# A change to a kernel

A Trainium2 kernel in raw Bass. Each change is traced through the code before it is run; then its result is given, and at the end why.

## The inputs

From the reference program:

~~~python
D_MODEL = 1024
BATCH = 1
SEQ = 512
DEPTH = 2
DEC_BATCH = 8
DEC_SEQ = 1
PAST_LEN = 2048
PAGE_SIZE = 128
N_A_LAYERS = DEPTH // 2
N_B_LAYERS = DEPTH - N_A_LAYERS
D_FF = 2816
HG_HEADS = 8
HG_DK = D_MODEL // HG_HEADS
HG_DV = D_MODEL // HG_HEADS
HG_CHUNK = 64
MLA_HEADS = 8
QK_NOPE = 128
QK_ROPE = 64
V_HEAD = 128
KV_RANK = 256
Q_RANK = 384
ROPE_THETA = 10000.0
Q_BLOCK = 128
EPS = 1e-6
SM_SCALE = (QK_NOPE + QK_ROPE) ** -0.5
kernel_name = 'hgrn2_mla_yoco_macaron_step'
_drawn_inputs = setup_inputs
def setup_inputs(seed: int = 0) -> dict:
    key = jax.random.key(seed)
    ks = iter(jax.random.split(key, 40))
    D = D_MODEL
    n_pages = PAST_LEN // PAGE_SIZE
    n_pool = (DEC_BATCH * n_pages * 5) // 4
    def nrm(shape, scale):
        return scale * jax.random.normal(next(ks), shape, jnp.float32)
    def gain(shape):
        return 1.0 + nrm(shape, 0.02)
    page_table = jax.random.permutation(next(ks), n_pool)[: DEC_BATCH * n_pages]
    page_table = page_table.reshape(DEC_BATCH, n_pages).astype(jnp.int32)
    return {
        'x_prompt': nrm((BATCH, SEQ, D), 1.0),
        'x_sample': nrm((DEC_BATCH, DEC_SEQ, D), 1.0),
        'c_prompt': nrm((BATCH, D), 1.0),
        'c_sample': nrm((DEC_BATCH, D), 1.0),
        'state_hgrn': nrm((N_A_LAYERS, DEC_BATCH, HG_HEADS, HG_DK, HG_DV), 0.5),
        'cache_ckv': nrm((n_pool, PAGE_SIZE, KV_RANK), 1.0),
        'cache_krope': nrm((n_pool, PAGE_SIZE, QK_ROPE), 1.0),
        'page_table': page_table,
        'w_ada': nrm((DEPTH, D, 9 * D), 0.5 * D ** -0.5),
        'b_ada': nrm((DEPTH, 9 * D), 0.02),
        'g_norm': gain((DEPTH, 3, D)),
        'w_ffn_gu': nrm((DEPTH, 2, D, 2 * D_FF), D ** -0.5),
        'w_ffn_down': nrm((DEPTH, 2, D_FF, D), D_FF ** -0.5),
        'hg_w_in': nrm((N_A_LAYERS, D, 4 * D), D ** -0.5),
        'hg_lb': nrm((N_A_LAYERS + 1, D), 0.5),
        'hg_g_out': gain((N_A_LAYERS, D)),
        'hg_w_out': nrm((N_A_LAYERS, D, D), D ** -0.5),
        'kv_w_ada': nrm((D, 2 * D), 0.5 * D ** -0.5),
        'kv_b_ada': nrm((2 * D,), 0.02),
        'kv_g_norm': gain((D,)),
        'kv_w_down': nrm((D, KV_RANK + QK_ROPE), D ** -0.5),
        'kv_g_latent': gain((KV_RANK,)),
        'kv_w_uk': nrm((KV_RANK, MLA_HEADS, QK_NOPE), KV_RANK ** -0.5),
        'kv_w_uv': nrm((KV_RANK, MLA_HEADS, V_HEAD), KV_RANK ** -0.5),
        'q_w_down': nrm((N_B_LAYERS, D, Q_RANK), D ** -0.5),
        'q_g_norm': gain((N_B_LAYERS, Q_RANK)),
        'q_w_up': nrm((N_B_LAYERS, Q_RANK, MLA_HEADS, QK_NOPE + QK_ROPE), Q_RANK ** -0.5),
        'attn_w_out': nrm((N_B_LAYERS, MLA_HEADS * V_HEAD, D), (MLA_HEADS * V_HEAD) ** -0.5),
        'g_final': gain((D,)),
    }
def setup_inputs(seed=0):
    import zlib
    import numpy as np
    out = dict(_drawn_inputs(seed))
    spreads = {}
    factors = {'cache_ckv': 5.157,
     'cache_krope': 8.0,
     'g_norm': 3.114,
     'hg_g_out': 8.0,
     'kv_g_norm': 8.438,
     'kv_g_latent': 8.012,
     'q_g_norm': 8.0,
     'g_final': 2.732,
     'kv_b_ada': 2.759}
    for name, (base, spread) in spreads.items():
        noise = np.random.default_rng([zlib.crc32(name.encode()), seed]).standard_normal(out[name].shape)
        drawn = base * np.exp(spread * noise) if base else spread * noise
        out[name] = __import__('jax').numpy.asarray(drawn.astype(out[name].dtype))
    for name, factor in factors.items():
        out[name] = (out[name] * factor).astype(out[name].dtype)
    return out
~~~

## The kernel

This version passes the check below. Parts that the changes do not touch are left out, as marked.

~~~python
from contextlib import ExitStack, contextmanager
import concourse.bass as bass
from concourse import mybir
F32 = mybir.dt.float32
F32R = mybir.dt.float32r
U32 = mybir.dt.uint32
I32 = mybir.dt.int32
ALU = mybir.AluOpType
ACT = mybir.ActivationFunctionType
AX_X = mybir.AxisListType.X
P = 128
D = 1024
KD = D // P
NP = 512
NS = 8
NT = NP + NS
HT = NT // 2
# ... lines 18 to 23 left out
RK = KV // P
RQ = 384
QK = RQ // P
ROPE = 64
# ... lines 28 to 30 left out
SEQS = 1 + NS
# ... lines 32 to 37 left out
ADA_W = 256
ADA_L = 9 * D // ADA_W
C_L0, C_KV, C_L1 = 0, 72, 88
NMOD = 160
# ... lines 42 to 44 left out
K_ID, K_ROT, K_CAUS, K_COMB, K_NEW, K_END = 0, 128, 256, 384, 400, 464
# ... lines 46 to 61 left out
    def add(self, key, by=1):
        self.n[key] = self.n.get(key, 0) + by
    def at(self, key, extra=0, times=1):
        v = self.n.get(key, 0) * times + extra
        if self.i is not None and self.per.get(key, 0):
            return self.i * (self.per[key] * times) + v
        return v
# ... lines 69 to 74 left out
        before = dict(self.n)
# ... lines 76 to 84 left out
def hgrn_events(project):
    t = (lambda a, n: [("tiles", a, n)]) if project else (lambda a, n: [])
    ada = (lambda j: [("ada", j, 0)]) if project else (lambda j: [])
    comb = (lambda j: [("comb", j, 0)]) if project else (lambda j: [])
    g = lambda kind, j=0: [(kind, j, 0)]
    return (g("vt") + t(0, 3) + g("level", 0) + t(3, 3) + g("level", 1) + t(6, 3) + g("level", 2) + t(9, 3)
            + g("level", 3) + t(12, 2) + g("outer", 0) + t(14, 2) + ada(0) + g("level", 4) + t(16, 2) + comb(0)
            + g("level", 5) + t(18, 2) + g("outer", 1) + t(20, 2) + g("level", 6) + t(22, 2) + g("level", 7)
# ... lines 93 to 99 stand in the diff
    with ctx:
        at = [(nc.sbuf_base + 63) // 64 * 64]
        def place(name, shape, dt=F32, where=None):
            words = 1
            for s in shape[1:]:
                words *= s
            off = at[0] if where is None else where
            if where is None:
                at[0] += (4 * words + 63) // 64 * 64
            return nc.alloc_sbuf_tensor_at(name, list(shape), dt, offset=off)
# ... lines 110 to 118 left out
        def sem(name):
            return ctx.enter_context(nc.semaphore(name))
        x = place("x", [P, KD, NT])
        hn_hi = place("hn_hi", [P, KD, NT], F32R)
        hn_lo = place("hn_lo", [P, KD, NT], F32R)
# ... lines 124 to 126 left out
        mods = place("mods", [P, NMOD, SEQS])
        bias = place("bias", [P, NMOD])
        vec = place("vec", [P, NVEC])
        amod = place("amod", [P, KD, SEQS])
# ... lines 131 to 136 left out
        comb = cst[0:2 * SEQS, K_COMB:K_COMB + SEQS]
        newmask = cst[0:H, K_NEW:K_NEW + 64]
        ident_r = place("ident_r", [P, P], F32R)
        ones = place("ones", [P, P])
        eps = place("eps", [P, 1])
# ... lines 142 to 147 stand in the diff
        lmask = place("lmask", [P, 8, P], U32, tabs)
        lat = at[0]
        ck_hi = place("ck_hi", [P, RK, NT], F32R)
        ck_lo = place("ck_lo", [P, RK, NT], F32R)
        kr2 = place("kr2", [P, NT])
# ... lines 153 to 158 left out
        sq = place("sq", [P, 2, NT])
        root = place("root", [P, NT])
        rstd = place("rstd", [P, NT])
        tn = place("tn", [P, 2, NT])
        tt = place("tt", [P, 2, NT])
# ... lines 164 to 198 left out
        pair = [ps[:, 2 * b:2 * b + 2, 0:HT] for b in range(3)]
        def two(ap):
            return ap.rearrange("p (h n) -> p h n", h=2)
# ... lines 202 to 208 left out
        slot_used = sem("slot_multiplied")
# ... lines 210 to 215 left out
        x_placed = sem("x_placed")
        rows_copied = sem("ada_rows_copied")
# ... lines 218 to 223 stand in the diff
        tn_done = sem("normed_chunk")
        aff_done = sem("modulated_chunk")
        hn_done = sem("hn_chunk_split")
        gate_done = sem("gate_chunk_multiplied")
        gate_read = sem("gate_chunk_read")
        up_read = sem("up_chunk_read")
        hid_done = sem("hidden_chunk_split")
        res_done = sem("residual_chunk_multiplied")
        x_upd = sem("x_chunk_updated")
        proj_mid = sem("first_chunk_of_slot_multiplied")
# ... lines 234 to 249 left out
        z_read = sem("latent_chunk_read")
        z_done = sem("latent_chunk_multiplied")
# ... lines 252 to 306 left out
        def _(sp):
# ... lines 308 to 338 left out
            def ffn(l, j, ada=None):
                for m0, mn, kn in ((0, MFA, MFA // 2), (MFA, MFB, MFB // 2)):
                    if ada is not None:
                        view, first = ada
# ... lines 343 to 415 left out
        def _(pool):
# ... lines 417 to 485 left out
        def _(pe):
            T = Tally()
            def split():
                pe.wait_ge(split_done, T.at("slot", 1))
            def slabs(kn, width):
                b = T.n.get("slot", 0) % RAW
                return (w_hi[:, b, 0:kn * width].rearrange("p (k n) -> p k n", k=kn),
                        w_lo[b][:, 0:kn * width].rearrange("p (k n) -> p k n", k=kn))
            def tile(out, wh, wl, xh, xl, start, stop):
                for t in range(2):
                    c = slice(t * HT, (t + 1) * HT)
                    pe.matmul(out[:, t, :], wh, xh[:, c], start=start, stop=False)
                    pe.matmul(out[:, t, :], wh, xl[:, c], start=False, stop=False)
                    mm = pe.matmul(out[:, t, :], wl, xh[:, c], start=False, stop=stop)
                return mm
            def chunk(out, hi, lo, col, xh, xl, kn, fresh=False):
                for k in range(kn):
                    if fresh:
                        pe.wait_ge(hn_done, T.at("hn", k + 1))
                    mm = tile(out, hi[:, k, col:col + P], lo[:, k, col:col + P], xh[:, k, :], xl[:, k, :],
                              k == 0, k == kn - 1)
                return mm
            def ada():
                hi, lo = slabs(KD, ADA_W)
# ... lines 510 to 540 left out
            def sum_squares(n, out=2):
                for c in range(n):
                    pe.wait_ge(sq_done, T.at("sq", c + 1))
                    for t in range(2):
                        mm = pe.matmul(pair[out][:, t, :], ones[:], sq[:, c % 2, t * HT:(t + 1) * HT],
                                       start=(c == 0), stop=(c == n - 1))
# ... lines 547 to 563 stand in the diff
                with T.loop(pe, 2, {"slot": 4, "res": 4}):
                    for q in range(2):
                        for s in range(2):
                            hi, lo = slabs(kn, 256)
                            split()
                            for m in range(2):
                                if s == 0:
                                    pe.wait_ge(x_upd, T.at("res", m + 1))
                                for k in range(kn):
                                    c = slice(m * P, (m + 1) * P)
                                    mm = tile(pair[m], hi[:, k, c], lo[:, k, c], hid_hi[:, s * kn + k, :],
                                              hid_lo[:, s * kn + k, :], s == 0 and k == 0, s == 1 and k == kn - 1)
                                if s == 1 and m == 0:
                                    mm.then_inc(res_done, 1)
                            mm.then_inc(slot_used, 1)
                            T.add("slot")
                        T.add("res", 2)
            def ffn(with_ada):
                for half, mn in ((0, MFA), (1, MFB)):
                    pe.wait_ge(x_upd, T.at("res", 2))
# ... lines 584 to 599 left out
                    down(mn // 2)
                if with_ada:
                    ada_comb()
            def out_projection(fresh):
# ... lines 604 to 615 stand in the diff
                def att():
                    b = T.n.get("att", 0) % 2
                    pe.wait_ge(att_read[b], T.at(f"att{b}", 1))
                    T.add("att")
# ... lines 620 to 626 stand in the diff
                            if k == 0:
                                if c == 0:
                                    split()
                                    if not first:
                                        pe.wait_ge(i_read, T.at("proj"))
                                elif c == 1:
                                    if not first:
                                        pe.wait_ge(g_read, T.at("proj"))
                                elif c == 2:
                                    split()
# ... lines 637 to 644 stand in the diff
                            if k == 7:
                                mm.then_inc(slot_used if c % 2 else proj_mid, 1)
                                if c % 2:
# ... lines 648 to 655 stand in the diff
                        ada_comb()
                    elif kind == "vt":
# ... lines 658 to 710 left out
            def hgrn_norm():
# ... lines 712 to 724 left out
                pe.wait_ge(root_done, T.at("root"))
# ... lines 726 to 733 left out
            for c in range(KD):
                if c >= 4:
                    pe.wait_ge(x_placed, c - 3)
# ... lines 737 to 740 left out
                mm = pe.transpose(ps[:, 7, c * NS:(c + 1) * NS], xs[:, c * P:(c + 1) * P], ident[0:NS, 0:NS])
            mm.then_inc(x_t, 1)
# ... lines 743 to 751 stand in the diff
                for q in range(2):
                    hgrn_step(hgrn_events(True), q, False)
            hgrn_step(hgrn_events(True), 0, False)
# ... lines 755 to 768 stand in the diff
            pe.wait_ge(z_read, 1)
            chunk(pair[0], hi, lo, 0, hn_hi, hn_lo, KD).then_inc(slot_used, 1)
            T.add("slot")
            pe.wait_ge(z_read, 2)
            sum_squares(RK, 1)
            pe.wait_ge(z_read, 3)
            for t in range(2):
                mm = pe.matmul(pair[0][:, t, :], rot, zr[:, t * HT:(t + 1) * HT], start=True, stop=True)
            mm.then_inc(z_done, 1)
            pe.wait_ge(lat_done, 1)
            pe.wait_ge(rope_done, 1)
            for t in range(5):
                b = 6 + t % 2
                if t >= 2:
                    pe.wait_ge(nat_read, t - 1)
                s, n = (slice(t * P, (t + 1) * P), P) if t < 4 else (slice(NP, NT), NS)
# ... lines 785 to 803 stand in the diff
            pe.wait_ge(lat_done, 2)
            for hp in range(4):
                hi, lo = slabs(QK, 384)
                split()
                if hp:
                    pe.wait_ge(o_read, 2 * hp - 1)
                chunk(pair[0], hi, lo, 0, qc_hi, qc_lo, QK).then_inc(q_done, 1)
                if hp:
                    pe.wait_ge(o_read, 2 * hp)
                chunk(pair[1], hi, lo, P, qc_hi, qc_lo, QK).then_inc(q_done, 1)
                pe.wait_ge(q_copied, 6 * hp + 1)
                chunk(pair[0], hi, lo, 2 * P, qc_hi, qc_lo, QK).then_inc(slot_used, 1)
# ... lines 816 to 820 left out
                hi, lo = slabs(RK, 256)
# ... lines 822 to 853 left out
                hi, lo = slabs(RK, 256)
# ... lines 855 to 956 left out
            hi, lo = slabs(RK, D)
            for h in range(H):
                o = ps[:, 0, h * NS:(h + 1) * NS]
                for r in range(RK):
                    wh, wl = hi[:, r, h * P:(h + 1) * P], lo[:, r, h * P:(h + 1) * P]
                    pe.matmul(o, wh, ol_hi[:, r, :, h], start=(r == 0), stop=False)
                    pe.matmul(o, wh, ol_lo[:, r, :, h], start=False, stop=False)
                    mm = pe.matmul(o, wl, ol_hi[:, r, :, h], start=False, stop=(r == 1))
            mm.then_inc(slot_used, 1)
# ... lines 966 to 974 stand in the diff
                for half in range(2):
                    w = 2 * t + half
# ... lines 977 to 982 left out
        def _(act):
# ... lines 984 to 1014 left out
            def squares(n, source):
                for c in range(n):
                    src = source(c)
                    if T.n.get("sq", 0) + c >= 2:
                        act.wait_ge(stats_done, T.at("sq", c - 1))
                    act.activation(sq[:, c % 2, :], src, ACT.Square).then_inc(sq_done, 1)
                T.add("sq", n)
            def take_root(n, out=2):
                act.wait_ge(stats_done, T.at("sq"))
                act.activation(two(root[:]), pair[out], ACT.Sqrt, scale=1.0 / (n * P), bias=eps[:, 0:1]
                               ).then_inc(root_done, 1)
            def x_chunk(first):
                def source(c):
                    if first:
                        act.wait_ge(x_placed, KD + 1)
                    else:
# ... lines 1031 to 1045 stand in the diff
                split_hi()
                act.wait_ge(gate_done, T.at("up", 1))
                if T.n.get("up", 0) >= 2:
                    act.wait_ge(up_read, T.at("up"))
                act.activation(two(sg[:, T.n.get("up", 0) % 2, :]), pair[0], ACT.Silu).then_inc(gate_read, 1)
                T.add("up")
                T.add("slot")
            def ffn(with_ada):
                for half, mn in ((0, MFA), (1, MFB)):
# ... lines 1055 to 1059 left out
                    if with_ada:
                        with T.loop(act, (mn - 4) // 2, {"slot": 4, "split": 4, "up": 2, "ada": 2}):
                            for q in range(2):
                                hidden()
                                ada()
                        for m in range(2):
                            hidden()
                            ada()
                    for _ in range(8):
                        split_hi()
                        T.add("slot")
                T.add("res", 2 * KD)
            def out_projection():
                for _ in range(4):
                    split_hi()
                    T.add("slot")
                T.add("res", KD)
            def hgrn_step(events, q, h):
                def att():
                    b = T.n.get("att", 0) % 2
                    T.add("att")
# ... lines 1081 to 1087 stand in the diff
                            if not j < 8 * (c + 1) <= j + n:
                                continue
                            if c == 0:
                                act.wait_ge(proj_mid, T.at("proj", 1, 2))
                                act.activation(two(sgq[:]), pair[0], ACT.Sigmoid).then_inc(act_part, 1)
                            elif c == 1:
                                act.wait_ge(slot_used, T.at("slot", 1))
                                act.activation(two(s1[:]), pair[1], ACT.Sigmoid)
                                act.activation(two(s2[:]), pair[1], ACT.Sigmoid, scale=-1.0).then_inc(f_read, 1)
                                T.add("slot")
                            elif c == 2:
                                act.wait_ge(proj_mid, T.at("proj", 2, 2))
                                act.activation(two(vv[:, 1 - q, :]), pair[0], ACT.Copy).then_inc(i_read, 1)
                            else:
                                act.wait_ge(slot_used, T.at("slot", 1))
                                act.activation(two(sgg[:]), pair[1], ACT.Sigmoid).then_inc(act_part, 1)
# ... lines 1104 to 1107 left out
                    elif kind == "vt":
                        src, done, count, read = att()
                        act.wait_ge(done, count)
                        act.activation(vn[:].rearrange("p c k -> p (c k)"), src, ACT.Copy).then_inc(read, 1)
                    elif kind == "kt":
                        src, done, count, read = att()
                        act.wait_ge(done, count)
                        act.activation(kn_n[:].rearrange("p c k -> p (c k)"), src, ACT.Copy).then_inc(read, 1)
                    elif kind == "outer":
                        src, done, count, read = att()
# ... lines 1118 to 1123 left out
                    elif kind == "out":
                        src, done, count, read = att()
                        act.wait_ge(done, count)
                        act.activation(og[:, bass.ds(h, 1), 0:NP], src.unsqueeze(1), ACT.Copy).then_inc(read, 1)
                    elif kind == "outs":
                        src, done, count, read = att()
# ... lines 1130 to 1137 left out
            def hgrn_norm():
                act.wait_ge(att_read[0], T.at("att0", 1))
                act.wait_ge(att_read[1], T.at("att1", 1))
                for h in range(H + 1):
# ... lines 1142 to 1148 left out
                    if h >= 1:
                        g = h - 1
                        act.wait_ge(stats_done, T.at("sq", 0 if h == H else -1))
                        if g >= 2:
                            act.wait_ge(hn_done, T.at("hnd", g - 1))
                        act.activation(two(tt[:, g % 2, :]), pair[g % 2], ACT.Sqrt, scale=1.0 / P, bias=eps[:, 0:1]
                                       ).then_inc(root_done, 1)
# ... lines 1156 to 1165 left out
            act.activation(scf[:].rearrange("p k s -> p (k s)"), ps[:, 4, 0:KD * SEQS], ACT.Silu).then_inc(start_c, 1)
            act.activation(vec[:], ps[:, 5, 0:NVEC], ACT.Copy).then_inc(start_c, 1)
            act.activation(bias[:, 0:C_L1], ps[:, 5, 128:128 + C_L1], ACT.Copy).then_inc(start_c, 1)
            act.activation(bias[:, C_L1:NMOD], ps[:, 5, 256:256 + NMOD - C_L1], ACT.Copy).then_inc(start_c, 1)
            act.wait_ge(low_ready, 1)
            act.activation(low[:, 1, :], low[:, 0, :], ACT.Sigmoid, scale=-1.0).then_inc(low_done, 1)
            act.wait_ge(low_done, 1)
            act.activation(low[:, 0, :], low[:, 0, :], ACT.Sigmoid).then_inc(low_done, 1)
            ada_run(ADA_FIRST)
            norm(C_L0, True)
            ffn(True)
            norm(C_L0 + 24)
            hgrn_step(project_events(), 1, 0)
            per = {"slot": 8, "split": 8, "ada": 4, "proj": 2, "att": 30, "att0": 15, "att1": 15, "head": 2}
            with T.loop(act, 3, per) as i:
# ... lines 1181 to 1190 left out
            act.wait_ge(z_done, 1)
            act.activation(two(z[:, 0, :]), pair[0], ACT.Copy).then_inc(z_read, 1)
            act.wait_ge(slot_used, T.at("slot", 1))
            act.activation(two(z[:, 1, :]), pair[1], ACT.Copy).then_inc(z_read, 1)
            T.add("slot")
            split_hi()
            act.wait_ge(slot_used, T.at("slot", 1))
            act.activation(two(zr[:]), pair[0], ACT.Copy).then_inc(z_read, 1)
            T.add("slot")
            act.wait_ge(z_read, 2)
            squares(RK, lambda c: z[:, c, :])
            take_root(RK, 1)
            for t in range(5):
                act.wait_ge(nat_t, t + 1)
                if t in (2, 3):
                    act.wait_ge(nat_out[t % 2], 32)
                n = P if t < 4 else NS
                dst = nat[:, t % 2, :] if t < 4 else ckn[:]
                act.activation(dst, ps[0:n, 6 + t % 2, 0:KV + ROPE], ACT.Copy).then_inc(nat_read, 1)
            norm(C_L1)
            ffn(False)
            norm(C_L1 + 24)
            split_hi()
            act.wait_ge(z_done, 3)
            act.activation(two(qz[:, 0, :]), pair[0], ACT.Copy).then_inc(z_read, 1)
            act.wait_ge(slot_used, T.at("slot", 1))
            act.activation(two(qz[:, 1, :]), pair[1], ACT.Copy).then_inc(z_read, 1)
            T.add("slot")
            split_hi()
            act.wait_ge(slot_used, T.at("slot", 1))
            act.activation(two(qz[:, 2, :]), pair[0], ACT.Copy).then_inc(z_read, 1)
            T.add("slot")
            act.wait_ge(z_read, 6)
# ... lines 1224 to 1230 left out
            for hp in range(4):
# ... lines 1232 to 1246 left out
                src, done, count, read = att()
# ... lines 1248 to 1257 left out
                for u in range(9):
                    if u < 8:
                        w = 8 * hp + u
                        n = (u % 4 + 1) * P
                        src, done, count, read = att()
# ... lines 1263 to 1297 left out
                    T.add("seq")
            T.add("slot")
# ... lines 1300 to 1307 stand in the diff
                if t in (2, 3) and half == 0:
                    act.wait_ge(y_out[t % 2], 16)
                n = P if t < 4 else NS
                dst = ynat[:, t % 2, half * 512:(half + 1) * 512] if t < 4 else yns[:, half * 512:(half + 1) * 512]
                act.activation(dst, ps[0:n, 4 + w % 4, :], ACT.Copy).then_inc(y_copied, 1)
        @block.vector
        def _(dve):
            T = Tally()
            def link(ins):
                ins.then_inc(chain, 1)
                T.add("chain")
                dve.wait_ge(chain, T.at("chain"))
            def split_lo():
# ... lines 1321 to 1324 left out
                dve.wait_ge(hi_done, T.at("split", 1))
# ... lines 1326 to 1338 left out
            def ada_run(first, n):
# ... lines 1340 to 1342 left out
                if full:
                    with T.loop(dve, full, {"slot": 4, "split": 4, "comb": 4}) as i:
                        for j in range(4):
                            ada(i * 8 + 2 * (first + 4 + j))
                for j in range(4 + 4 * full, n):
                    ada(2 * (first + j))
            def split_act(src, hi, lo, done=None):
                link(dve.tensor_copy(hi, src))
# ... lines 1351 to 1356 stand in the diff
                                         vec[:, gain:gain + KD].unsqueeze(2).broadcast_to([P, KD, SEQS]), ALU.add, ALU.mult)
                if gate_base is not None:
                    if T.n.get("res", 0):
# ... lines 1360 to 1382 stand in the diff
                if col is not None:
                    add_mods(col)
                dve.wait_ge(slot_used, T.at("slot", 1))
                dve.wait_ge(gate_read, T.at("up", 2))
                if T.n.get("up", 0):
                    dve.wait_ge(hid_done, T.at("up"))
                dve.tensor_tensor(two(hf[:]), pair[1], two(sg[:, T.n.get("up", 0) % 2, :]), ALU.mult).then_inc(up_read, 1)
                dve.wait_ge(up_read, T.at("up", 2))
# ... lines 1391 to 1393 left out
            def residual(c, m):
                if m == 0:
                    dve.wait_ge(res_done, T.at("res", 1))
                else:
                    dve.wait_ge(slot_used, T.at("slot", 1))
                xc = x[:, bass.ds(c, 1), :]
                g0 = gate[:, bass.ds(c * SEQS, 1)]
                link(dve.tensor_tensor(t9[:, m, 0:NS], pair[m][:, 1, HT - NS:HT], gate[:, bass.ds(c * SEQS + 1, NS)],
                                       ALU.mult))
                for lo, hi, t in ((0, HT, 0), (HT, NP, 1)):
                    dve.scalar_tensor_tensor(xc[:, :, lo:hi], pair[m][:, t, 0:hi - lo].unsqueeze(1), g0,
                                             xc[:, :, lo:hi], ALU.mult, ALU.add)
                dve.tensor_tensor(xc[:, :, NP:NT], xc[:, :, NP:NT], t9[:, m, 0:NS].unsqueeze(1), ALU.add
                                  ).then_inc(x_upd, 1)
            def down():
                for c in range(0, KD, 2):
                    split_lo()
                    T.add("slot")
# ... lines 1412 to 1417 stand in the diff
                done = 0
                def with_ada(m):
# ... lines 1420 to 1422 left out
                for half, mn in ((0, MFA), (1, MFB)):
# ... lines 1424 to 1426 left out
                    else:
# ... lines 1428 to 1434 left out
                                T.add("slot")
                        done += mn - 4
                        for m in range(mn - 2, mn):
                            with_ada(m)
                            done += 1
                    down()
                if col is not None:
                    add_mods(col + 2 * (done - 1))
            def out_projection():
                for s in range(4):
# ... lines 1445 to 1450 stand in the diff
                def att():
                    b = T.n.get("att", 0) % 2
                    T.add("att")
# ... lines 1454 to 1460 stand in the diff
                            if not j < 8 * (c + 1) <= j + n:
                                continue
                            if c == 0:
                                dve.wait_ge(act_part, T.at("proj", 1, 2))
                                dve.tensor_tensor(two(qs[:, 1 - q, :]), pair[0], two(sgq[:]), ALU.mult).then_inc(q_read, 1)
                            elif c == 1:
# ... lines 1467 to 1469 left out
                                dve.tensor_scalar(kk[:, 1 - q, :], s2[:], ub, None, ALU.mult).then_inc(fk_done, 1)
                                T.add("slot")
                            elif c == 3:
                                dve.wait_ge(act_part, T.at("proj", 2, 2))
                                dve.tensor_tensor(gg[:, bass.ds(hnext, 1), :].rearrange("p a (h n) -> p (a h) n", h=2),
                                                  pair[1], two(sgg[:]), ALU.mult).then_inc(g_read, 1)
# ... lines 1476 to 1482 left out
                    elif kind == "level":
                        src, done, count, read = att()
# ... lines 1485 to 1505 left out
                    elif kind == "state":
                        src, done, count, read = att()
# ... lines 1508 to 1510 left out
                        for c in range(1, 4):
                            ins = dve.scalar_tensor_tensor(st[:, c, :], st[:, c - 1, :], tot[:, NP - 8 + c:NP - 7 + c],
# ... lines 1513 to 1518 left out
                    elif kind == "outer":
                        src, done, count, read = att()
# ... lines 1521 to 1524 left out
                        for b in range(4):
                            t = 4 * j + b
                            ins = dve.scalar_tensor_tensor(ss[:, q, t, :], ss[:, q, t, :], fg[:, q, NP + t:NP + t + 1],
# ... lines 1528 to 1572 left out
            dve.tensor_tensor(sc18[:, :, SEQS:], scv, sc18[:, :, 0:SEQS], ALU.subtract).then_inc(sc_done, 1)
# ... lines 1574 to 1576 left out
            for c in range(KD):
                dve.wait_ge(x_t, c + 1)
                dve.tensor_copy(x[:, c, 0:NP], ps[:, c % 4, :]).then_inc(x_placed, 1)
            dve.wait_ge(x_t, KD + 1)
            dve.tensor_copy(x[:, :, NP:NT], ps[:, 7, 0:KD * NS].rearrange("p (c s) -> p c s", c=KD)).then_inc(x_placed, 1)
# ... lines 1582 to 1587 stand in the diff
            hgrn_step(project_events(), 1, None, 0, (C_KV, C_L1))
            per = {"slot": 8, "split": 8, "comb": 4, "proj": 2, "att": 30, "att0": 15, "att1": 15, "head": 2,
# ... lines 1590 to 1609 left out
            dve.tensor_copy(cnew[:], z[:, 0:RK, NP:NT]).then_inc(lat_done, 1)
            dve.wait_ge(s_tab, 32)
            cos, sin = cossin[:, 0, :], cossin[:, 1, :]
            dve.wait_ge(z_read, 3)
            dve.tensor_tensor(kr2[:], zr[:], cos, ALU.mult)
# ... lines 1615 to 1620 stand in the diff
            ffn()
            norm(C_L1 + 24, V_NORM + 32, C_L1 + 40, 1.0)
# ... lines 1623 to 1628 left out
            dve.memset(t9[:, 1, 0:1], 0.0).then_inc(lat_done, 1)
# ... lines 1630 to 1634 left out
            for hp in range(4):
# ... lines 1636 to 1643 left out
                for s in range(2):
                    rp = slice(s * ROPE, (s + 1) * ROPE)
                    ins = dve.tensor_tensor(qr[rp, s, :], qr[rp, s, :], tn_m[rp, :], ALU.add)
# ... lines 1647 to 1650 left out
                src, done, count, read = att()
# ... lines 1652 to 1659 left out
                for u in range(9):
                    if u < 8:
                        w = 8 * hp + u
                        t = u % 4
                        src, done, count, read = att()
# ... lines 1665 to 1688 left out
            with T.loop(dve, NS // 2, per) as i:
                for q in range(2):
# ... lines 1691 to 1703 left out
                    dve.tensor_scalar(smx[:, 1:2], smx[:, 0:1], -SM_SCALE, None, ALU.mult).then_inc(smax_done, 1)
# ... lines 1705 to 1707 left out
                    dve.tensor_scalar(ol[:], ps[0:H, 3, 0:KV], smx[:, 3:4], None, ALU.mult).then_inc(ol_done, 1)
# ... lines 1709 to 1715 left out
            dve.wait_ge(slot_used, T.at("slot", 1))
            T.add("slot")
            heads = ps[:, 0, 0:H * NS].rearrange("p (h s) -> p h s", h=H)
            link(dve.tensor_copy(hn_hi[:, :, NP:NT], heads))
            dve.tensor_tensor(hn_lo[:, :, NP:NT], heads, hn_hi[:, :, NP:NT], ALU.subtract).then_inc(os_split, 1)
# ... lines 1721 to 1727 stand in the diff
                                         ALU.mult, ALU.mult).then_inc(y_done, 1)
_INS = ["x_prompt", "x_sample", "c_prompt", "c_sample", "state_hgrn", "cache_ckv", "cache_krope", "page_table", "w_ada",
# ... lines 1730 to 1734 left out
def _tables():
# ... lines 1736 to 1738 left out
    half = ROPE // 2
    for base in (0, ROPE):
# ... lines 1741 to 1774 left out
~~~

## The check

Each version is built for the chip and then run in the instruction-level simulator with its race detector on. The run must end, and the outputs must be finite and agree with the reference within bounds. A version can fail by a data race, a semaphore race, a deadlock, NaN or inf, wrong values, a read of memory that it has not written, or a refusal by the build. The simulator fills memory that was never written with NaN and refuses most reads of bytes that still belong to an earlier tile. The race detector takes semaphore waits and drains, with what follows from them, as order. Queue order serves between TensorE's matmuls and transposes, except in the row-tile case below; on another engine it does not order a compute instruction's write after an earlier compute instruction's read, whatever the distance. It also counts as data races, when nothing orders them, two engines on one PSUM bank and 32-partition quadrant, reads included; two matmuls from different row tiles of one tiling mode into one bank and quadrant; and two Pool instructions in which different Q7 cores both read or both write the same 16 partitions, the cores being counted from each operand's start partition. A wait on an engine's compute instruction covers its earlier compute instructions. Most reads of SBUF or PSUM bytes last written under another tensor's name are refused, padding included.

## Change 1, to the kernel above

~~~diff
--- before.py
+++ after.py
@@ -93,7 +93,7 @@
             + t(24, 2) + g("kt") + t(26, 2) + g("state") + t(28, 2) + g("out") + t(30, 2) + ada(1)
             + g("outs") + comb(1))
 def project_events():
-    return [("tiles", 0, 16), ("ada", 0, 0), ("tiles", 16, 8), ("comb", 0, 0), ("tiles", 24, 8), ("ada", 1, 0),
+    return [("fresh", 0, 16), ("ada", 0, 0), ("tiles", 16, 8), ("comb", 0, 0), ("tiles", 24, 8), ("ada", 1, 0),
             ("comb", 1, 0)]
 def build(nc, a, y_prompt, y_sample, st_prompt, st_sample, ckv_prompt, kr_prompt, ckv_sample, kr_sample):
     ctx = ExitStack()
@@ -142,6 +142,7 @@
         low = place("low", [P, 2, H])
         rows = place("rows", [2 * SEQS, ADA_W])
         t9 = place("t9", [P, 2, SEQS])
+        ts = place("ts", [P, KD, NS])
         pt_sb = place("pt_sb", [1, NS * NPG], I32)
         tabs = at[0]
         cossin = place("cossin", [P, 2, NT])
@@ -218,6 +219,10 @@
         comb_done = sem("ada_rows_combined")
         mods_added = sem("mods_added")
         chain = sem("vector_step")
+        xsq_done = sem("x_squares_made")
+        xsq_added = sem("x_squares_added")
+        x_stats = sem("x_squares_summed")
+        x_root = sem("x_root_taken")
         sq_done = sem("squares_made")
         stats_done = sem("squares_summed")
         root_done = sem("root_taken")
@@ -547,17 +552,39 @@
                     mm.then_inc(stats_done, 1)
                 T.add("sq", n)
                 T.add("root")
+            def x_squares():
+                pe.wait_ge(xsq_added, T.at("xn", KD, KD))
+                for t in range(2):
+                    mm = pe.matmul(pair[2][:, t, :], ones[:], rstd[:, t * HT:(t + 1) * HT], start=True, stop=True)
+                mm.then_inc(x_stats, 1)
+                T.add("xn")
+            def fresh_pair(hi, lo):
+                for k in range(KD):
+                    pe.wait_ge(hn_done, T.at("hn", k + 1))
+                    ends = []
+                    for m in range(2):
+                        c = slice(m * P, (m + 1) * P)
+                        ends.append(tile(pair[m], hi[:, k, c], lo[:, k, c], hn_hi[:, k, :], hn_lo[:, k, :], k == 0,
+                                         k == KD - 1))
+                T.add("hn", KD)
+                return ends
             def hidden(fresh=False, combine=False):
                 hi, lo = slabs(KD, 2 * P)
                 split()
                 pe.wait_ge(gate_read, T.at("up", 1))
-                chunk(pair[0], hi, lo, 0, hn_hi, hn_lo, KD, fresh).then_inc(gate_done, 1)
+                if fresh:
+                    pe.wait_ge(up_read, T.at("up", 1))
+                    gate_end, up_end = fresh_pair(hi, lo)
+                    gate_end.then_inc(gate_done, 1)
+                    up_end.then_inc(slot_used, 1)
+                    T.add("up")
+                    T.add("slot")
+                    return
+                chunk(pair[0], hi, lo, 0, hn_hi, hn_lo, KD).then_inc(gate_done, 1)
                 if combine:
                     ada_comb()
                 pe.wait_ge(up_read, T.at("up", 1))
                 chunk(pair[1], hi, lo, P, hn_hi, hn_lo, KD).then_inc(slot_used, 1)
-                if fresh:
-                    T.add("hn", KD)
                 T.add("up")
                 T.add("slot")
             def down(kn):
@@ -604,12 +631,16 @@
                 for s in range(4):
                     hi, lo = slabs(KD, 256)
                     split()
+                    if fresh and s == 0:
+                        pe.wait_ge(x_upd, T.at("res", 2))
+                        ends = fresh_pair(hi, lo)
                     for m in range(2):
-                        pe.wait_ge(x_upd, T.at("res", m + 1))
-                        mm = chunk(pair[m], hi, lo, m * P, hn_hi, hn_lo, KD, fresh and s == 0 and m == 0)
+                        if fresh and s == 0:
+                            mm = ends[m]
+                        else:
+                            pe.wait_ge(x_upd, T.at("res", m + 1))
+                            mm = chunk(pair[m], hi, lo, m * P, hn_hi, hn_lo, KD)
                         mm.then_inc(slot_used if m else res_done, 1)
-                        if fresh and s == 0 and m == 0:
-                            T.add("hn", KD)
                     T.add("slot")
                     T.add("res", 2)
             def hgrn_step(events, q, first):
@@ -620,7 +651,13 @@
                     T.add(f"att{b}")
                     return ps[:, 4 + b, :], att_done[b]
                 for kind, j, n in events:
-                    if kind == "tiles":
+                    if kind == "fresh":
+                        split()
+                        i_end, f_end = fresh_pair(*slabs(KD, 2 * P))
+                        i_end.then_inc(proj_mid, 1)
+                        f_end.then_inc(slot_used, 1)
+                        T.add("slot")
+                    elif kind == "tiles":
                         for idx in range(j, j + n):
                             c, k = divmod(idx, KD)
                             hi, lo = slabs(KD, 2 * P)
@@ -637,8 +674,6 @@
                                     pe.wait_ge(q_read, T.at("proj", 1))
                                 else:
                                     pe.wait_ge(f_read, T.at("proj", 1))
-                            if first and c == 0:
-                                pe.wait_ge(hn_done, T.at("hn", k + 1))
                             col = (c % 2) * P
                             mm = tile(pair[c % 2], hi[:, k, col:col + P], lo[:, k, col:col + P], hn_hi[:, k, :],
                                       hn_lo[:, k, :], k == 0, k == 7)
@@ -648,8 +683,6 @@
                                     T.add("slot")
                                 if c == 3:
                                     T.add("proj")
-                                if first and c == 0:
-                                    T.add("hn", KD)
                     elif kind == "ada":
                         ada()
                     elif kind == "comb":
@@ -743,9 +776,9 @@
             pe.wait_ge(x_placed, KD + 1)
             pe.wait_ge(sc_done, 1)
             ada_run(ADA_FIRST)
-            sum_squares(KD)
+            x_squares()
             ffn(True)
-            sum_squares(KD)
+            x_squares()
             hgrn_step(project_events(), 1, True)
             per = {"slot": 8, "ada": 4, "comb": 4, "proj": 2, "att": 30, "att0": 15, "att1": 15, "level": 16, "head": 2}
             with T.loop(pe, 3, per):
@@ -755,14 +788,14 @@
             hgrn_step(hgrn_events(False), 1, False)
             hgrn_norm()
             out_projection(True)
-            sum_squares(KD)
+            x_squares()
             ffn(True)
-            sum_squares(KD)
+            x_squares()
             hi, lo = slabs(KD, 256)
             split()
-            for m in range(2):
-                chunk(pair[m], hi, lo, m * P, hn_hi, hn_lo, KD, m == 0).then_inc(slot_used if m else z_done, 1)
-            T.add("hn", KD)
+            z_end, slot_end = fresh_pair(hi, lo)
+            z_end.then_inc(z_done, 1)
+            slot_end.then_inc(slot_used, 1)
             T.add("slot")
             hi, lo = slabs(KD, P)
             split()
@@ -785,19 +818,19 @@
                 for r in range(RK):
                     pe.transpose(ps[0:n, b, r * P:(r + 1) * P], z[:, r, s], ident)
                 pe.transpose(ps[0:n, b, KV:KV + ROPE], kr2[0:ROPE, s], ident[0:ROPE, 0:ROPE]).then_inc(nat_t, 1)
-            sum_squares(KD)
+            x_squares()
             ffn(False)
-            sum_squares(KD)
+            x_squares()
             for s, n in ((0, 2), (1, 1)):
                 hi, lo = slabs(KD, 256 if s == 0 else P)
                 split()
-                for m in range(n):
-                    if s:
-                        pe.wait_ge(z_read, 4)
-                    mm = chunk(pair[m], hi, lo, m * P, hn_hi, hn_lo, KD, s == 0 and m == 0)
-                    mm.then_inc(slot_used if m == n - 1 else z_done, 1)
-                    if s == 0 and m == 0:
-                        T.add("hn", KD)
+                if s == 0:
+                    z_end, slot_end = fresh_pair(hi, lo)
+                    z_end.then_inc(z_done, 1)
+                else:
+                    pe.wait_ge(z_read, 4)
+                    slot_end = chunk(pair[0], hi, lo, 0, hn_hi, hn_lo, KD)
+                slot_end.then_inc(slot_used, 1)
                 T.add("slot")
             pe.wait_ge(z_read, 5)
             sum_squares(QK, 1)
@@ -966,9 +999,9 @@
             T.add("slot")
             pe.wait_ge(os_split, 1)
             out_projection(False)
-            sum_squares(KD)
+            x_squares()
             ffn(False)
-            sum_squares(KD)
+            x_squares()
             pe.wait_ge(y_done, KD)
             for t in range(5):
                 s, n = (slice(t * P, (t + 1) * P), P) if t < 4 else (slice(NP, NT), NS)
@@ -1031,15 +1064,25 @@
                         act.wait_ge(x_upd, T.at("res", 3 + c - KD))
                     return x[:, c, :]
                 return source
+            def x_squares(first=False):
+                source = x_chunk(first)
+                for c in range(KD):
+                    src = source(c)
+                    if T.n.get("xn", 0) or c >= 2:
+                        act.wait_ge(xsq_added, T.at("xn", c - 1, KD))
+                    act.activation(sq[:, c % 2, :], src, ACT.Square).then_inc(xsq_done, 1)
+                act.wait_ge(x_stats, T.at("xn", 1))
+                act.activation(two(root[:]), pair[2], ACT.Sqrt, scale=1.0 / D, bias=eps[:, 0:1]).then_inc(x_root, 1)
+                T.add("xn")
             def norm(base, first=False):
-                squares(KD, x_chunk(first))
-                take_root(KD)
+                x_squares(first)
                 for c in range(KD):
                     act.wait_ge(tn_done, T.at("hn", c + 1))
                     if c >= 2:
                         act.wait_ge(hn_done, T.at("hnd", c - 1))
-                    act.activation(tt[:, c % 2, 0:NP], tn[:, c % 2, 0:NP], ACT.Identity, scale=amod[:, c, 0:1],
-                                   bias=mods[:, base + c, 0:1]).then_inc(aff_done, 1)
+                    mod = dict(scale=amod[:, c, 0:1], bias=mods[:, base + c, 0:1])
+                    act.activation(tt[:, c % 2, 0:NP], tn[:, c % 2, 0:NP], ACT.Identity, **mod)
+                    act.activation(hn_hi[:, c, 0:NP], tn[:, c % 2, 0:NP], ACT.Identity, **mod).then_inc(aff_done, 1)
                 T.add("hn", KD)
                 T.add("hnd", KD)
             def hidden():
@@ -1081,7 +1124,7 @@
                     T.add(f"att{b}")
                     return ps[:, 4 + b, :], att_done[b], T.at(f"att{b}"), att_read[b]
                 for kind, j, n in events:
-                    if kind == "tiles":
+                    if kind in ("tiles", "fresh"):
                         if j % 16 == 0:
                             split_hi()
                         for c in range(4):
@@ -1300,8 +1343,7 @@
             out_projection()
             norm(C_L1 + 48)
             ffn(False)
-            squares(KD, x_chunk(False))
-            take_root(KD)
+            x_squares()
             for w in range(10):
                 t, half = divmod(w, 2)
                 act.wait_ge(y_t, w + 1)
@@ -1351,6 +1393,14 @@
                 ins = dve.tensor_tensor(lo, src, hi, ALU.subtract)
                 if done is not None:
                     ins.then_inc(done, 1)
+            def add_square(c):
+                dve.wait_ge(xsq_done, T.at("xn", c + 1, KD))
+                if c == 0:
+                    return
+                if c >= 2:
+                    dve.wait_ge(xsq_added, T.at("xn", c, KD))
+                first = sq[:, 0, :] if c == 1 else rstd[:]
+                dve.tensor_tensor(rstd[:], first, sq[:, c % 2, :], ALU.add).then_inc(xsq_added, 2 if c == 1 else 1)
             def norm(base, gain, gate_base, factor):
                 dve.wait_ge(mods_added, T.at("comb"))
                 dve.scalar_tensor_tensor(amod[:], mods[:, base + KD:base + 2 * KD, :], 1.0,
@@ -1360,23 +1410,25 @@
                         dve.wait_ge(x_upd, T.at("res", 2, 2))
                     dve.tensor_scalar(gate[:], mods[:, gate_base:gate_base + KD, :].rearrange("p c s -> p (c s)"),
                                       factor, None, ALU.mult)
-                dve.wait_ge(root_done, T.at("root", 1))
-                T.add("root")
+                add_square(KD - 1)
+                T.add("xn")
+                dve.wait_ge(x_root, T.at("xn"))
                 link(dve.reciprocal(rstd[:], root[:]))
-                def finish(c):
-                    b = c % 2
-                    dve.wait_ge(tn_done, T.at("hn", c + 1))
-                    link(dve.tensor_tensor(t9[:, 0, 0:NS], tn[:, b, NP:NT], amod[:, c, 1:SEQS], ALU.mult))
-                    link(dve.tensor_tensor(tt[:, b, NP:NT], t9[:, 0, 0:NS], mods[:, base + c, 1:SEQS], ALU.add))
-                    dve.wait_ge(aff_done, T.at("hn", c + 1))
-                    split_act(tt[:, b, :], hn_hi[:, c, :], hn_lo[:, c, :], hn_done)
                 for c in range(KD + 1):
                     if c < KD:
                         if c >= 2:
                             dve.wait_ge(aff_done, T.at("hn", c - 1))
-                        dve.tensor_tensor(tn[:, c % 2, :], x[:, c, :], rstd[:], ALU.mult).then_inc(tn_done, 1)
-                    if c:
-                        finish(c - 1)
+                        dve.tensor_tensor(tn[:, c % 2, 0:NP], x[:, c, 0:NP], rstd[:, 0:NP], ALU.mult).then_inc(tn_done, 1)
+                    if c == 0:
+                        link(dve.tensor_tensor(ts[:], x[:, :, NP:NT], rstd[:, NP:NT].unsqueeze(1).broadcast_to([P, KD, NS]),
+                                               ALU.mult))
+                        link(dve.tensor_tensor(ts[:], ts[:], amod[:, :, 1:SEQS], ALU.mult))
+                        link(dve.tensor_tensor(ts[:], ts[:], mods[:, base:base + KD, 1:SEQS], ALU.add))
+                        split_act(ts[:], hn_hi[:, :, NP:NT], hn_lo[:, :, NP:NT])
+                    else:
+                        dve.wait_ge(aff_done, T.at("hn", c))
+                        dve.tensor_tensor(hn_lo[:, c - 1, 0:NP], tt[:, (c - 1) % 2, 0:NP], hn_hi[:, c - 1, 0:NP],
+                                          ALU.subtract).then_inc(hn_done, 1)
                 T.add("hn", KD)
             def hidden(m, col=None):
                 split_lo()
@@ -1412,6 +1464,8 @@
                     split_lo()
                     for m in range(2):
                         residual(c + m, m)
+                        if c + m >= 2:
+                            add_square(c + m - 1)
                     T.add("slot")
                     T.add("res")
             def ffn(col=None):
@@ -1445,6 +1499,8 @@
                     split_lo()
                     for m in range(2):
                         residual(2 * s + m, m)
+                        if 2 * s + m >= 2:
+                            add_square(2 * s + m - 1)
                     T.add("slot")
                     T.add("res")
             def hgrn_step(events, q, h, hnext, ada_cols):
@@ -1454,7 +1510,7 @@
                     T.add(f"att{b}")
                     return ps[:, 4 + b, :], att_done[b], T.at(f"att{b}"), att_read[b]
                 for kind, j, n in events:
-                    if kind == "tiles":
+                    if kind in ("tiles", "fresh"):
                         if j % 16 == 0:
                             split_lo()
                         for c in range(4):
@@ -1582,6 +1638,8 @@
             dve.wait_ge(start_c, 4)
             dve.wait_ge(s_tab, 16)
             ada_run(0, ADA_FIRST)
+            for c in range(1, KD - 1):
+                add_square(c)
             norm(C_L0, V_NORM, C_L0 + 16, 0.5)
             ffn(C_L0 + 2 * ADA_FIRST)
             norm(C_L0 + 24, V_NORM + 8, C_L0 + 40, 1.0)
@@ -1615,6 +1673,8 @@
             dve.wait_ge(z_done, 2)
             link(dve.tensor_tensor(two(tn[:, 0, :]), pair[0], two(sin), ALU.mult))
             dve.tensor_tensor(kr2[:], kr2[:], tn[:, 0, :], ALU.add).then_inc(rope_done, 1)
+            for c in range(1, KD - 1):
+                add_square(c)
             norm(C_L1, V_NORM + 24, C_L1 + 16, 0.5)
             for j in range(2):
                 dve.wait_ge(nat_out[j], 64)
@@ -1721,7 +1781,8 @@
             out_projection()
             norm(C_L1 + 48, V_NORM + 40, C_L1 + 64, 0.5)
             ffn()
-            dve.wait_ge(root_done, T.at("root", 1))
+            add_square(KD - 1)
+            dve.wait_ge(x_root, T.at("xn", 1))
             link(dve.reciprocal(rstd[:], root[:]))
             for c in range(KD):
                 dve.scalar_tensor_tensor(yt[:, c, :], x[:, c, :], vec[:, V_FINAL + c:V_FINAL + c + 1], rstd[:],
~~~

### Trace

1. Hunks in order.
- `project_events`: the first 16 tiles become one "fresh" event.
- New tile `ts` [128, 8, 8], 256 bytes per partition.
- New semaphores `xsq_done`, `xsq_added`, `x_stats`, `x_root`.
- PE: `x_squares` (one matmul pair, `ones` by `rstd`, into `pair[2]`, banks 4 and 5) and `fresh_pair` (`pair[0]` and `pair[1]` interleaved over k). `hidden`, `out_projection`, `hgrn_step` and the projections use `fresh_pair`; calls of `sum_squares(KD)` become `x_squares()`.
- ACT: `x_squares` replaces `squares` and `take_root` for x; `norm` makes both `tt` and `hn_hi` for columns 0:512; "fresh" is handled as tiles; the final norm is changed.
- DVE: `add_square` accumulates into `rstd`; `norm` is reworked around `ts`; `down` and `out_projection` call `add_square`; two explicit runs of `add_square(1..6)`; the final norm is changed.

2. Counting of the handshake in one norm. ACT writes `sq[:, c % 2, :]` and raises `xsq_done` once per square. DVE's `add_square(1)` raises `xsq_added` by 2 and each later one by 1, so after chunk c the count is 8·xn + c + 1. ACT waits `T.at("xn", c - 1, KD)`. At c=2 it needs 1 and gets 2; at c=4 it needs 3, which is chunk 2 added; at c=7 it needs 6, which is chunk 5 added. With xn=1, c=0 needs 7 (chunk 6 of the former norm) and c=1 needs 8. The slots of `sq` are never overwritten early, and the totals close at 8 per norm.

3. Is the matmul's operand overwritten too soon? PE waits for 8·(xn+1), reads `rstd`, and raises `x_stats`. ACT waits on that, reads `pair[2]`, and raises `x_root`. DVE waits on `x_root` before `dve.reciprocal(rstd[:], root[:])`. That chain orders the PE read before the DVE write. The operand has the same fp32 form as `sq` had.

4. First norm. DVE runs `for c in range(1, KD - 1): add_square(c)`, chunks 1 to 6, then `norm` runs `add_square(7)`. ACT meanwhile is in `norm(C_L0, True)` making squares 0 to 7. Nothing there requires DVE beyond the adds. It ends with xsq_done = 8, xsq_added = 8, and xn = 1 on all three engines.

5. `norm` body. The sample columns go through `ts` by four linked steps (three links and the link in `split_act`). For the prompt columns ACT writes `tt` and then `hn_hi`, with `aff_done` on the second; DVE waits `T.at("hn", c)` at trip c, which is chunk c-1 finished, and then subtracts. At c=2, tn slot 0 is rewritten after `T.at("hn", c - 1)` = 1, chunk 0 read. `tt` is protected by ACT's `hn_done` wait from c=2. At the last trip c=8 only the subtraction of chunk 7 runs, so `hn_done` rises by 8. The subtraction's sample columns precede chunk 0's `hn_done`, which is on a later DVE compute instruction and so covers them. Closed.

6. PE `fresh_pair` in `hidden`: it waits `gate_read` and `up_read` before touching both pairs, and adds "hn" by 8 once. In the "fresh" event no pair wait is taken, but PE has waited `hn_done`, which comes after DVE's earlier work on those pairs. Counts match ACT's `proj_mid` and `slot_used` waits. `T.add("proj")` still comes at c == 3 in the second tiles event.

7. Now the first `ffn`, with xn = 1. Where does DVE call `add_square`, and where does ACT produce the matching square? DVE's `down()` is
`for c in range(0, KD, 2):` ... `residual(c + m, m)`, `if c + m >= 2: add_square(c + m - 1)`.
`def down():` takes no argument, so it does not distinguish which half is running. DVE's `ffn` has `for half, mn in ((0, MFA), (1, MFB)):` and, at the level inside that loop, a bare `down()`. So it runs in half 0 and again in half 1.

8. Half 0 by hand. Trip c=0: `residual(0, 0)` and `residual(1, 1)`; c+m is 0 and 1, no add. Trip c=2, m=0: `residual(2, 0)`, then `add_square(1)`, which waits `xsq_done` at least `T.at("xn", 2, KD)` = 1·8 + 2 = 10. The value is 8 after the first norm.

9. Can ACT raise it to 10 during half 0? `xsq_done` is incremented only in ACT's `x_squares`, called from `norm` and from the final norm. ACT's `ffn` ends each half with `for _ in range(8): split_hi()`, also inside the half loop, and then goes on to half 1's hidden slots. The next `x_squares` comes with `norm(C_L0 + 24)`, after `ffn(True)` has returned, that is after both halves. `T.add("res", 2 * KD)` confirms 16 residual chunks per ffn, so there are two downs against one set of squares. ACT's lines 1055-1059 are left out, but they lie in the hidden part, ahead of the `split_hi` loop, and a square of an updated x made there would not match `x_chunk`.

10. Can ACT get through half 1 without DVE? ACT's `hidden` waits `gate_done`, from PE's `hidden`, which waits `split()`, that is `split_done` for that slot; PE also has to finish `down` of half 0. In `down`, PE at pass res=4 waits `x_upd` at `T.at("res", m + 1)`, and DVE has stopped at the chunk 2 residual, with chunk 3 never applied. DVE also never does `split_lo` for the fifth slot of that down. So PE stops, the weight slots are not freed, ACT never reaches `x_squares`, and DVE waits for it.

11. Could a loop object or an extra square close it? The PE side's `x_squares()` occurs once after `ffn(True)`, consistent with one sum per ffn. No increment of `xsq_done` exists elsewhere in the diff, and it is a new semaphore, so no unseen old line raises it.

12. Remaining places. In `out_projection` there is one pass of four slots; DVE's `add_square(1)` at s=1 needs ACT past four `split_hi`, and only one residual pass exists there, so the pairing is right. The explicit adds before `norm(C_L1, ...)` match the unchanged x after the latent branch; `link` on `tn` there covers DVE's earlier reads of `rstd`. `ts` is 256 bytes per partition and is written before it is read.

13. Ranking. The first norm is ordered, and no race is found before the first ffn. The wait in half 0's `down` is certain on every schedule: 10 is needed, 8 is available, and the producer is downstream of the waiter. The forecast is a hang at the third residual chunk of the first ffn's first half.

Verdict before the run: it deadlocks (chance of passing: 3 in 100).

### Result

The version deadlocked.

~~~text
DeadlockException: Deadlock detected!
simulate(): machine quiescent with 43 timeline(s) still parked — deadlock:
  core 0 I-14455: parked on SemWait { wait: SyncWait { sync_type: semaphore, id: 106, ant_name: Some("weights_landed2"), wait_mode: sem_ge_imm, wait_value: Some(768), wait_reg: None }, receive_overhead_ns: 8 }
  core 0 I-16550: parked on SemWait { wait: SyncWait { sync_type: semaphore, id: 122, ant_name: Some("x_squares_made"), wait_mode: sem_ge_imm, wait_value: Some(10), wait_reg: None }, receive_overhead_ns: 11 }
  core 0 I-19928: parked on SemWait { wait: SyncWait { sync_type: semaphore, id: 110, ant_name: Some("slot_multiplied"), wait_mode: sem_ge_reg, wait_value: None, wait_reg: Some("SP_tmp_367") }, receive_overhead_ns: 0 }
  core 0 I-2427: parked on SemWait { wait: SyncWait { sync_type: semaphore, id: 150, ant_name: Some("states_made"), wait_mode: sem_ge_reg, wait_value: None, wait_reg: Some("Pool_tmp_2424") }, receive_overhead_ns: 8 }
  core 0 I-3416: parked on SemWait { wait: SyncWait { sync_type: semaphore, id: 137, ant_name: Some("x_chunk_updated"), wait_mode: sem_ge_reg, wait_value: None, wait_reg: Some("PE_tmp_3413") }, receive_overhead_ns: 29 }
[cut]
~~~

## Trying a fix

Steps 7 to 10 found it: DVE's `x_squares_made` wait for 10 is `add_square(1)` in half 0's `down()`, with 8 available. Only the last half may add. There the adds should also start late, since ACT splits eight slots before squaring. The message is cut.

~~~diff
--- before.py
+++ after.py
@@ -1458,5 +1458,5 @@
                 dve.tensor_tensor(xc[:, :, NP:NT], xc[:, :, NP:NT], t9[:, m, 0:NS].unsqueeze(1), ALU.add
                                   ).then_inc(x_upd, 1)
-            def down():
+            def down(last):
                 for c in range(0, KD, 2):
                     split_lo()
@@ -1465,6 +1465,7 @@
                     for m in range(2):
                         residual(c + m, m)
-                        if c + m >= 2:
-                            add_square(c + m - 1)
+                        if last and c + m >= 4:
+                            for d in range(1 if c + m == 4 else c + m - 1, c + m):
+                                add_square(d)
                     T.add("slot")
                     T.add("res")
@@ -1492,5 +1493,5 @@
                             with_ada(m)
                             done += 1
-                    down()
+                    down(half == 1)
                 if col is not None:
                     add_mods(col + 2 * (done - 1))
~~~

Half 0 now asks for no squares. In half 1 the adds of chunks 1 to 3 follow residual 4, when DVE has made six of its eight `split_lo` calls in that `down`; if the left-out ring is deep enough, ACT can then finish its splits. Chunks 4 to 6 follow one by one, and `norm` adds chunk 7, so the count closes at 8. The remaining risk is a second fault beyond the first ffn, in left-out lines or in the values. Chance of passing: 77 in 100.

The patched version passed the check.

The run confirms that the half-0 adds caused the deadlock. The patched version, not run on a chip, cures it: half 0 adds no squares. It gives up the earlier adds of chunks 1 and 2 in half 1's `down`; chunk 3's add followed residual 4 in change 1 as well. No run tested that delay apart from the half test, so its need is unproven, and it rests on a guess at the left-out ring depth. `out_projection` keeps its early adds and passed.

## Why change 1 failed

The deciding rule, from the code and the message, is that no increment which a wait needs may lie behind that wait. Before the change the squares were waited for by PE in `sum_squares`, after both halves had returned, so DVE's `down()` could serve both halves alike.

A chip would be harmed too: the Trainium skill's page on debugging hangs names unsatisfiable semaphore waits as a cause of hangs.

The trace in hindsight. The forecast of a hang was right. Steps 7 to 9 decided it. One reason in step 10 fails. Its stop of PE at `x_upd` fits the parked wait on `x_chunk_updated`. Its other reason, the missing fifth `split_lo`, did not hold PE: chunk 2's residual had waited on `res_done` for the pass at res=2, so PE is parked in the fifth slot or later, and in `down` the call `split()` stands before the `x_upd` wait and had been passed. Why that slot already counted as split lies in left-out lines. Step 12's pairing in `out_projection` is borne out: the patched version leaves it as it was and passes. The trace did not ask whether half 1, with ACT's squares behind eight `split_hi`, would also stall. The run does not settle that for the undelayed adds; with the delay of the patched version it does not stall.

To carry over. When a reduction is moved into a loop on one engine, check in which passes of the enclosing loop the other engine makes its operands, and whether that producer must first pass work that waits on the consumer.
